# A change to a kernel

A Trainium2 kernel in Tile. Each change is traced through the code before it is run; then its result is given, and at the end why.

## The inputs

From the reference program:

~~~python
D_MODEL = 1024
BATCH = 1
SEQ = 2048
DEPTH = 1
DEC_BATCH = 8
DEC_SEQ = 16
PAST_LEN = 256
CHUNK = 64
MIX_WIDTH = D_MODEL
HG_WIDTH = MIX_WIDTH // 2
HG_HEAD_DIM = 128
HG_HEADS = HG_WIDTH // HG_HEAD_DIM
ATT_WIDTH = MIX_WIDTH - HG_WIDTH
ATT_HEAD_DIM = 64
ATT_HEADS = ATT_WIDTH // ATT_HEAD_DIM
LEFT_CHUNKS = 8
ATT_REACH = LEFT_CHUNKS * CHUNK
BAND = ATT_REACH + CHUNK
REL_CLIP = 128
N_REL = 2 * REL_CLIP + 1
D_FF = 4 * D_MODEL
IN_WIDTH = 4 * HG_WIDTH + 3 * ATT_WIDTH
SPLITS = [HG_WIDTH, 2 * HG_WIDTH, 3 * HG_WIDTH, 4 * HG_WIDTH,
          4 * HG_WIDTH + ATT_WIDTH, 4 * HG_WIDTH + 2 * ATT_WIDTH]
EPS = 1e-6
NEG = -1e30
kernel_name = 'hymba_hgrn2_chunkband_stream_step'
_drawn_inputs = setup_inputs
def setup_inputs(seed: int = 0) -> dict:
    key = jax.random.key(seed)
    ks = jax.random.split(key, 16)
    n = lambda k, shape, s: (jax.random.normal(k, shape, jnp.float32) * s)
    att_cache_len = min(ATT_REACH, PAST_LEN)
    return {
        'x_prompt': n(ks[0], (BATCH, SEQ, D_MODEL), 1.0),
        'x_sample': n(ks[1], (DEC_BATCH, DEC_SEQ, D_MODEL), 1.0),
        'state_hgrn': n(ks[2], (DEPTH, DEC_BATCH, HG_HEADS, HG_HEAD_DIM, HG_HEAD_DIM), 0.5),
        'cache_k': n(ks[3], (DEPTH, DEC_BATCH, att_cache_len, ATT_HEADS, ATT_HEAD_DIM), 1.0),
        'cache_v': n(ks[4], (DEPTH, DEC_BATCH, att_cache_len, ATT_HEADS, ATT_HEAD_DIM), 1.0),
        'lb_param': n(ks[5], (DEPTH, HG_WIDTH), 0.5),
        'norm1_g': 1.0 + n(ks[6], (DEPTH, D_MODEL), 0.1),
        'w_in': n(ks[7], (DEPTH, D_MODEL, IN_WIDTH), D_MODEL ** -0.5),
        'hg_norm_g': 1.0 + n(ks[8], (DEPTH, HG_WIDTH), 0.1),
        'rel_bias': n(ks[9], (DEPTH, ATT_HEADS, N_REL), 0.5),
        'att_norm_g': 1.0 + n(ks[10], (DEPTH, ATT_WIDTH), 0.1),
        'w_out': n(ks[11], (DEPTH, MIX_WIDTH, D_MODEL), MIX_WIDTH ** -0.5),
        'norm2_g': 1.0 + n(ks[12], (DEPTH, D_MODEL), 0.1),
        'w_up': n(ks[13], (DEPTH, D_MODEL, D_FF), D_MODEL ** -0.5),
        'w_down': n(ks[14], (DEPTH, D_FF, D_MODEL), 0.5 * D_FF ** -0.5),
        'final_norm_g': 1.0 + n(ks[15], (D_MODEL,), 0.1),
    }
def setup_inputs(seed=0):
    import zlib
    import numpy as np
    out = dict(_drawn_inputs(seed))
    spreads = {}
    factors = {}
    for name, (base, spread) in spreads.items():
        noise = np.random.default_rng([zlib.crc32(name.encode()), seed]).standard_normal(out[name].shape)
        drawn = base * np.exp(spread * noise) if base else spread * noise
        out[name] = __import__('jax').numpy.asarray(drawn.astype(out[name].dtype))
    for name, factor in factors.items():
        out[name] = (out[name] * factor).astype(out[name].dtype)
    return out
~~~

## The kernel

This version passes the check below. Parts that the changes do not touch are left out, as marked.

~~~python
from contextlib import ExitStack
import concourse.bass as bass
import concourse.tile as tile
from concourse import mybir
from concourse.masks import make_identity
from concourse._compat import with_exitstack
F32 = mybir.dt.float32
F32R = mybir.dt.float32r
BF16 = mybir.dt.bfloat16
U8 = mybir.dt.uint8
AF = mybir.ActivationFunctionType
ALU = mybir.AluOpType
PSUM = bass.MemoryType.PSUM
DRAM = bass.MemoryType.DRAM
P = 128
D = 1024
KT = D // P
NPT = 16
NTT = 17
HGH = 4
AH = 8
DFF = 4096
EPS = 1e-6
BIG = 1e30
WC = 256
GROUPS = [[0, 1, 16], [2, 3, 4], [5, 6, 7], [8, 9, 10], [11, 12, 13], [14, 15]]
GROUPS_M = [list(range(0, 5)), list(range(5, 11)), list(range(11, 17))]
TODO = [("p", 0), ("p", 1)]
for _g in range(2, len(GROUPS)):
    TODO += [("p", _g), ("o", range(3 * _g - 6, 3 * _g - 3))]
TODO.append(("o", range(12, 14)))
NV = 10
HN = KT * P * max(len(x) for x in GROUPS_M)
def splits(n):
    k = -(-n // 512)
    s = n // k
    return [(i * s, s) for i in range(k)]
LAG1, LAG = 18.0, 36.0
class Ctx:
    pass
def consts(c, pool):
    nc = c.nc
    c.ident = pool.tile([P, P], F32, name="ident")
    make_identity(nc, c.ident)
# ... lines 45 to 51 stand in the diff
    n = a.shape[-1]
    t = pool.tile([P, n], F32, name=name)
    c.nc.sync.dma_start(out=t, in_=a.broadcast_to([P, n]))
    return t
def gain_rows(c, t, a, ps_pool, tag):
    nc = c.nc
    n = a.shape[-1]
    nc.sync.dma_start(out=t[0:1, :], in_=a)
    def spread():
        for o in range(0, n, 512):
            ps = ps_pool.tile([P, 512], F32, tag=tag, name="grow_ps")
            nc.tensor.matmul(ps, c.ones[0:1, :], t[0:1, o:o + 512], start=True, stop=True)
            nc.scalar.copy(t[:, o:o + 512], ps)
    return spread
def rsq(c, ss, n, width, key="", r=None):
    nc = c.nc
    if r is None:
        r = c.small.tile([P, 8], F32, tag="r" + key, name="r", bufs=4)
    nc.gpsimd.tensor_scalar(out=r[:, :n], in0=ss, scalar1=1.0 / width, scalar2=EPS,
                            op0=ALU.mult, op1=ALU.add)
# ... lines 72 to 79 left out
def rows(c, prompt, sample, t):
    return prompt[t * P:(t + 1) * P, :] if t < NPT else sample
def transpose_split(c, src, hi, lo, col, nk=KT):
    nc = c.nc
    for k0 in range(0, nk, 4):
        ps = c.ps_tx.tile([P, 4, P], F32, tag=c.ps_tx_tag, name="tx")
# ... lines 86 to 95 left out
def weave(a, na, b, nb):
    done = [0.0, 0.0]
# ... lines 98 to 100 left out
    while any(live):
# ... lines 102 to 116 left out
        else:
            done[i] += w
            idle = 0
            yield w
def run(gen):
    for w in gen:
        assert w is not None
class HT:
    def __init__(self, c, tiles):
        self.c, self.tiles, self.next, self.ld = c, tiles, 0, []
        self.hi, self.lo = c.hT
    def ready(self):
        return True
    def pre(self, n=1):
        while n and len(self.ld) < len(self.tiles) and self.ready():
            self.ld.append(self.load(self.tiles[len(self.ld)]))
            n -= 1
    def add(self):
        j = self.next
        if j == len(self.tiles) or not self.ready():
            return
        self.next += 1
        self.pre(j + 1 - len(self.ld))
        self.put(self.ld[j], slice(j * P, (j + 1) * P))
# ... lines 141 to 154 stand in the diff
    def put(self, x, col):
        c, nc = self.c, self.c.nc
        xT, rb = x
        ps = c.ps_tx.tile([P, 4, P], F32, tag=c.ps_tx_tag, name="rT")[:, 0, :]
        nc.tensor.matmul(ps, rb, c.ident, start=True, stop=True)
        nc.vector.tensor_tensor(out=xT, in0=xT, in1=ps[:, None, :].broadcast_to([P, KT, P]), op=ALU.mult)
# ... lines 161 to 168 stand in the diff
    for t in list(tiles) + [None]:
        if x is not None:
            token_scale(c, last, x)
        if t is not None:
            last, x = t, c.xst.tile([P, D], F32, tag="x", name="x")
            c.nc.scalar.dma_start(out=x, in_=rows(c, c.x_prompt, c.x_sample, t))
        yield
class OT(HT):
    def __init__(self, c, tiles, ready=lambda: True):
        super().__init__(c, tiles)
        self.ready = ready
    def load(self, t):
        c = self.c
        og = c.xin.tile([P, D], F32, tag="x", name="og")
        c.nc.sync.dma_start(out=og, in_=c.og[t * P:(t + 1) * P, :])
        return og
    def put(self, og, col):
        transpose_split(self.c, og, self.hi, self.lo, col.start)
def wpools(c, s, bufs, raws, xs):
    c.xin = s.enter_context(c.tc.tile_pool(reuse_waits="tile", name="xin", bufs=xs))
    c.junk = s.enter_context(c.tc.tile_pool(reuse_waits="tile", name="junk", bufs=1))
    c.wraw = s.enter_context(c.tc.tile_pool(reuse_waits="tile", name="wraw", bufs=raws))
    c.wsp = s.enter_context(c.tc.tile_pool(reuse_waits="tile", name="wsp", bufs=bufs))
RAW, PIECE, NPIECE = 1024, 512, 8
class W:
    def __init__(self, c, w, ncol=WC, pool=None):
        nc = c.nc
        self.p = []
        self.kp = kp = PIECE // ncol
        for r0 in range(0, w.shape[1], RAW):
            raw = c.wraw.tile([P, RAW], F32, tag="wraw", name="wraw")
            nc.sync.dma_start(out=raw, in_=w[:, r0:r0 + RAW])
            for o in range(0, RAW, PIECE):
                self.p.append(tuple(x.rearrange("p (k c) -> p k c", k=kp)
                                    for x in wsplit(c, raw[:, o:o + PIECE], pool)))
    def hi(self, k, s):
# ... lines 205 to 248 stand in the diff
    for gi in range(len(GROUPS_M)):
        for i in range(DFF // 512):
            if not gi or (gi == len(GROUPS_M) - 1 and i == DFF // 512 - 1):
# ... lines 252 to 263 stand in the diff
        while at < len(srcs) and cur + used + srcs[at][0] <= NPIECE:
            ahead.append((srcs[at][0], srcs[at][1]()))
            used += srcs[at][0]
            at += 1
    ahead.append((srcs[0][0], srcs[0][1]()))
    used, at = srcs[0][0], 1
    yield None
    while ahead:
        n, w = ahead.pop(0)
# ... lines 273 to 275 left out
def mm3(c, ps, pairs, parts=1):
    nc = c.nc
    n = len(pairs)
    for i, (lh, ll, rh, rl) in enumerate(pairs):
        nc.tensor.matmul(ps, lh, rh, start=(i == 0), stop=False)
        nc.tensor.matmul(ps, lh, rl, start=False, stop=False)
        nc.tensor.matmul(ps, ll, rh, start=False, stop=(i == n - 1))
        if (i + 1) % (n // parts) == 0 and i + 1 < n:
            yield
PARTS = 2
Y1, Y2 = 1.7, 1.7
def proj_fm(c, w, hT, n, parts=PARTS):
    hi, lo = hT.hi, hT.lo
# ... lines 289 to 291 left out
            ps = c.ps_mm.tile([P, 512], F32, tag="mm", name="mm")[:, :cn]
# ... lines 293 to 296 left out
def proj_tm(c, w, hT, js, parts=PARTS):
    hi, lo = hT.hi, hT.lo
    full = slice(0, WC)
    for j in js:
        ts = slice(j * P, (j + 1) * P)
        ps = c.ps_mm.tile([P, 512], F32, tag="mm", name="mm")[:, :WC]
        for _ in mm3(c, ps, [(hi[:, k, ts], lo[:, k, ts], w.hi(k, full), w.lo(k, full)) for k in range(KT)], parts):
            yield j, None
        yield j, ps
def fm_cost(cs):
    return 0.01 * (cs.stop - cs.start) / PARTS
TM_COST = 2.6 / PARTS
def lower_bound(c, pool):
# ... lines 310 to 314 left out
    row = c.small.tile([P, P], F32, tag="rb", name="rb", bufs=3)[0:4, :]
    nc.sync.dma_start(out=row, in_=c.lb_param.rearrange("o (h p) -> (o h) p", p=P))
    ps = c.ps_tx.tile([P, 4, P], F32, tag=c.ps_tx_tag, name="lbT")[:, 0, :4]
    nc.tensor.transpose(ps, row, c.ident[0:4, 0:4])
# ... lines 319 to 321 left out
    nc.vector.tensor_tensor(out=a, in0=a, in1=mx, op=ALU.subtract)
    nc.scalar.activation(e, a, AF.Exp)
    nc.vector.reciprocal(a, e)
    nc.vector.tensor_tensor(out=e, in0=e, in1=a, op=ALU.mult)
    nc.vector.tensor_tensor(out=c.lb, in0=e, in1=e, op=ALU.subtract)
    nc.vector.tensor_scalar(out=c.lb1, in0=c.lb, scalar1=-1.0, scalar2=1.0, op0=ALU.mult, op1=ALU.add)
def hgrn_proj(c, gs, start):
    nc = c.nc
    hT = start
    GMAX = max(len(x) for x in GROUPS) * P
    flat = c.qf
    b = c.h0p.tile([P, HN], F32, tag="h_lo", name="bias")
    c.bias = b[:, :AH * 640].rearrange("p (h k) -> p h k", h=AH)
    c.oa = b[:, AH * 640:AH * 640 + D]
# ... lines 336 to 363 stand in the diff
                    for x in (2 * o, 2 * o + HGH * GMAX))
        for ch in range(2):
            w = next(c.ws)
            for f, cs, ps in proj_fm(c, w, hT, n):
                if ps is None:
                    yield fm_cost(cs)
# ... lines 370 to 376 stand in the diff
                yield fm_cost(cs)
        if 1 <= gi <= 4:
            att_bias(c, 2 * gi - 2, 2)
        for ch in range(2):
            w = next(c.ws)
            for f, cs, ps in proj_fm(c, w, hT, n):
# ... lines 383 to 407 stand in the diff
    c.hT0 = hT
def hgrn_tile(c, g, j, t, seq):
    nc = c.nc
    sample = t == NPT
    ts = slice(j * P, (j + 1) * P)
    q, f = g.q[:, :, ts], g.f[:, :, ts]
    top = 16 if sample else P
    qp = c.hw.tile([P, HGH, P], F32, tag="qp", name="qp")
    ks = c.hw.tile([P, HGH, P], F32, tag="ks", name="ks")
    tp = c.hw.tile([P, HGH * P], F32, tag="tp", name="tp")
    sc = c.hw.tile([P, HGH, P], F32, tag="sc", name="sc")
    nc.vector.tensor_tensor(out=qp, in0=q, in1=f, op=ALU.mult)
    nc.scalar.activation(ks, f, AF.Copy, bias=1.0, scale=-1.0)
    ps = c.ps_sc.tile([P, HGH, P], F32, tag=f"sc{seq % 2}", name="ps_sc")
    for h in range(HGH):
        nc.tensor.matmul(ps[:, h, :], ks[:, h, :], q[:, h, :], start=True, stop=True)
    nc.vector.tensor_tensor(out=sc, in0=ps, in1=c.ident[:, None, :].broadcast_to([P, HGH, P]), op=ALU.mult)
# ... lines 425 to 427 left out
        ps = c.ps_sc.tile([P, HGH, P], F32, tag=f"sc{seq % 2}", name="ps_sc")
# ... lines 429 to 462 left out
    v, gate = g.v[j], g.gate[j]
    ps = c.ps_st.tile([P, HGH, P], F32, tag="st", name="ps_kt")
# ... lines 465 to 468 left out
    po = c.ps_o.tile([P, HGH, P], F32, tag="o", name="ps_o")
    vv = v.rearrange("p (h d) -> p h d", h=HGH)
    if not sample:
        first = t == 0
# ... lines 473 to 511 left out
    ss = c.small.tile([P, 4], F32, tag="ss4", name="ss4", bufs=4)
    junk = c.junk.tile([P, P], BF16, tag="junkh", name="junk")
    for h in range(HGH):
        nc.scalar.activation(junk, po[:, h, :], AF.Square, accum_out=ss[:, h:h + 1])
    r = rsq(c, ss, 4, 128, "h")
    ob = c.ob.tile([P, 512], F32, tag="ob", name="ob")
    for h in range(HGH):
        hs = slice(h * P, (h + 1) * P)
        nc.vector.scalar_tensor_tensor(out=ob[:, hs], in0=po[:, h, :], scalar=r[:, h:h + 1], in1=gate[:, hs],
                                       op0=ALU.mult, op1=ALU.mult)
# ... lines 522 to 524 left out
def phase_hgrn(c):
    tc, nc = c.tc, c.nc
    with ExitStack() as s:
        def pool(name, bufs, **k):
            return s.enter_context(tc.tile_pool(reuse_waits="tile", name=name, bufs=bufs, **k))
        cp = pool("h_const", 1)
        c.xst = pool("h_xst", 1)
        c.smp = pool("h_smp", 1)
        c.sig = pool("h_sig", 2)
# ... lines 534 to 555 stand in the diff
        nc.sync.dma_start(out=mf, in_=c.m_lev)
        nc.vector.tensor_copy(c.lmask.rearrange("p l (h t) -> p l h t", h=HGH),
                              mf.rearrange("p (l t) -> p l t", l=5)[:, :, None, :].broadcast_to([P, 5, HGH, 64]))
        c.brow = cp.tile([P, 8], F32, name="brow")
        nc.sync.dma_start(out=c.brow, in_=c.m_row)
        c.qm = [cp.tile([P, 4 * 144], F32, name=f"qm{i}") for i in range(2)]
        for x in c.qm:
            nc.gpsimd.memset(x, 0.0)
        c.hgain = cp.tile([P, 512], F32, name="hgain")
        c.hgain_put = gain_rows(c, c.hgain, c.hg_g, c.ps_tx, c.ps_tx_tag)
        gs = [Ctx() for _ in GROUPS]
        for g in gs:
            g.ready = g.fq = False
        def turn(act):
            while True:
                idle = True
                for x in list(act):
                    w = next(x, 0)
# ... lines 574 to 576 left out
                    if w is not None:
# ... lines 578 to 608 left out
def att_group(c, g, tiles):
    nc = c.nc
    tiles = [t for t in tiles if t < NPT]
    oT = c.ob.tile([P, 3, 4, P], F32, tag="oT", name="oT", bufs=1)
    rs = [c.small.tile([P, AH], F32, tag=f"rsum{j}", name="rs") for j in range(len(tiles))]
    for ft in range(4):
        while g.nk <= ft or (ft >= 2 and not g.nv):
            yield None
        poT = c.ps_po.tile([P, 4, P], F32, tag="po", name="ps_oT")
        q, ql = g.q[ft]
        for j, i in enumerate(tiles):
            nk = min(i, 4) + 1
            Wn = nk * P
            k0 = 512 + j * P + P - Wn
# ... lines 623 to 626 left out
            Ss = [c.ps_s.tile([P, 2, 512], F32, tag="S", name="S") for _ in range(2)]
# ... lines 628 to 668 left out
        ps = c.ps_po.tile([P, 4, P], F32, tag="po", name="tr")
# ... lines 670 to 679 left out
    g.fin = True
def att_sample(c, qbd, kraw, vs):
# ... lines 682 to 687 left out
    for b in range(8):
# ... lines 689 to 693 left out
        S = c.ps_smp.tile([P, 512], F32, tag="sp", name="S")
# ... lines 695 to 711 left out
        ps = c.ps_smp.tile([P, 4, P], F32, tag="sp", name="tr")
# ... lines 713 to 717 left out
        po = c.ps_smp.tile([P, 4, P], F32, tag="sp", name="ps_os")[:, :, :32]
# ... lines 719 to 726 left out
    for ft in range(4):
        po = c.ps_smp.tile([P, 8, 32], F32, tag="sp", name="ps_on")
# ... lines 729 to 733 left out
    ps = c.ps_smp.tile([P, 4, P], F32, tag="sp", name="tr")
    for ft in range(4):
        nc.tensor.transpose(ps[:, ft, :], oT[:, ft, :], c.ident)
    o = c.smp.tile([P, 512], F32, tag="oa", name="oa")
    nc.scalar.copy(o, ps.rearrange("p a b -> p (a b)"))
    att_finish(c, o, NPT)
def att_proj(c, gs):
    todo = TODO
    fin = {t: gs[g] for g, ts in enumerate(GROUPS) for t in ts}
# ... lines 743 to 747 left out
    hT, vt = c.hT0, c.vt
    for i, (kind, g) in enumerate(todo):
        nxt = src(i + 1)
        last = i == len(todo) - 1
# ... lines 752 to 755 left out
        hT = nxt
def out_group(c, oT, nxt, pool=None):
    nc = c.nc
    for ch in range(D // WC):
        w = W(c, c.w_out[ch], pool=pool) if pool else next(c.ws)
        cs = slice(ch * WC, (ch + 1) * WC)
# ... lines 762 to 774 left out
    for _, ps in proj_tm(c, w, oT, [j]):
# ... lines 776 to 787 left out
        for _, ps in proj_tm(c, w, hT, [j]):
# ... lines 789 to 791 left out
def att_proj_group(c, gs, gi, vt, hT, nxt):
    nc = c.nc
    GMAX = max(len(x) for x in GROUPS) * P
    g = gs[gi]
    tiles = GROUPS[gi]
# ... lines 797 to 805 left out
    for ch in range(2):
        w = next(c.ws)
        for f, cs, ps in proj_fm(c, w, hT, n):
# ... lines 809 to 823 left out
    for ch in range(2):
        w = next(c.ws)
        for f, cs, ps in proj_fm(c, w, hT, n):
# ... lines 827 to 830 left out
            raw = c.krp.tile([P, GMAX], F32, tag="kraw", name="kraw")[:, :n]
# ... lines 832 to 855 left out
        for _, ps in proj_tm(c, w, hT, [j]):
# ... lines 857 to 867 left out
def phase_att(c):
    tc, nc = c.tc, c.nc
    GMAX = max(len(x) for x in GROUPS) * P
    with ExitStack() as s:
        def pool(name, bufs, **k):
            return s.enter_context(tc.tile_pool(reuse_waits="tile", name=name, bufs=bufs, **k))
# ... lines 874 to 881 left out
        c.ps_mm = pool("a_psmm", 3, space=PSUM)
        c.ps_po = pool("a_pspo", 1, space=PSUM)
        c.ps_tx, c.ps_tx_tag = c.ps_mm, "mm"
# ... lines 885 to 891 left out
        gs = [Ctx() for _ in GROUPS]
# ... lines 893 to 899 left out
def h_tiles(pool, g):
    g.hi, g.lo = (pool.tile([P, HN], F32R, tag=x, name=x).rearrange("p (k n) -> p k n", k=KT)
                  for x in ("h_hi", "h_lo"))
def prepare(c, tiles, g, ready=None, g2=None):
# ... lines 904 to 917 left out
def sample_mixer(c):
    tc, nc = c.tc, c.nc
    with ExitStack() as s:
        c.smp = s.enter_context(tc.tile_pool(reuse_waits="tile", name="s_smp", bufs=1))
# ... lines 922 to 935 left out
    with ExitStack() as s:
        op = s.enter_context(tc.tile_pool(reuse_waits="tile", name="s_oT", bufs=1))
# ... lines 938 to 940 left out
        o.hi, o.lo = (op.tile([P, KT, 3 * P], F32R, name="sT_" + x) for x in ("hi", "lo"))
# ... lines 942 to 945 left out
def prepare_away(c, pool, tiles, hd):
    nc = c.nc
    hd = [x.rearrange("p (k n) -> p k n", k=KT) for x in hd]
    for j, t in enumerate(tiles):
# ... lines 950 to 952 left out
        for k0 in range(0, KT, 4):
            ps = c.ps_tx.tile([P, 4, P], F32, tag=c.ps_tx_tag, name="tx")
            for k in range(4):
                nc.tensor.transpose(ps[:, k, :], x2[:, (k0 + k) * P:(k0 + k + 1) * P], c.ident)
            hi = pool.tile([P, 4, P], F32R, tag="sthi", name="sthi")
            lo = pool.tile([P, 4, P], F32R, tag="stlo", name="stlo")
            nc.scalar.copy(hi, ps)
            nc.vector.tensor_tensor(out=lo, in0=ps, in1=hi.bitcast(F32), op=ALU.subtract)
            for d, x in zip(hd, (hi, lo)):
                nc.sync.dma_start(out=d[:, k0:k0 + 4, j * P:(j + 1) * P], in_=x.bitcast(F32))
        yield 1.0
def fetch(c, g, hd):
    h_tiles(c.h0p, g)
    for k in range(KT):
        for d, x in zip(hd, (g.hi, g.lo)):
            c.nc.sync.dma_start(out=x.bitcast(F32)[:, k, :], in_=d.rearrange("p (k n) -> p k n", k=KT)[:, k, :])
def phase_mlp(c):
    tc, nc = c.tc, c.nc
    GMAX = max(len(g) for g in GROUPS_M) * P
    HALF = GMAX // 2
    full = slice(0, 512)
    top = ExitStack()
    base = top.enter_context(ExitStack())
    def pool(s, name, bufs, **k):
        return s.enter_context(tc.tile_pool(reuse_waits="tile", name=name, bufs=bufs, **k))
    cp = pool(base, "m_const", 1)
    c.ps_mm = pool(base, "m_psmm", 4, space=PSUM)
    c.ps_tx, c.ps_tx_tag = pool(base, "m_pstx", 2, space=PSUM), "tx"
# ... lines 981 to 987 stand in the diff
    def up(wu, g, n, dst, use=None):
        for f, cs, ps in proj_fm(c, wu, g, n, 1):
            u = dst(f, cs)
            nc.scalar.activation(u, ps, AF.Relu)
# ... lines 992 to 1000 stand in the diff
        if then:
            then()
        wd = next(c.ws)
        for j, y in enumerate(ys()):
            for dc, w in enumerate(wd):
                ps = c.ps_mm.tile([P, 512], F32, tag="mm", name="mm")
                list(mm3(c, ps, [at(k, j) + (w.hi(k, full), w.lo(k, full)) for k in range(2)]))
                ysl = y[:, dc * 512:(dc + 1) * 512]
                nc.vector.tensor_tensor(out=ysl, in0=ps, in1=ysl, op=ALU.add)
            yield j
    def group0(g, tiles, nxt):
# ... lines 1012 to 1017 stand in the diff
            def dst(f, cs):
                if not f and not cs.start:
                    st["h"], st["l"] = (pu.tile([P, 2, GMAX], F32R, tag=x, name=x) for x in ("uh", "ul"))
                return pu2.tile([P, 384], F32, tag="u2", name="u2")[:, :cs.stop - cs.start]
            def usplit(f, cs, u):
                h = st["h"][:, f, cs]
                nc.scalar.copy(h, u)
                nc.vector.tensor_tensor(out=st["l"][:, f, cs], in0=u, in1=h.bitcast(F32), op=ALU.subtract)
            def at(k, j):
                ts = slice(j * P, (j + 1) * P)
                return st["h"][:, k, ts], st["l"][:, k, ts]
            def get():
                if not ys:
                    for t in tiles:
                        y = py.tile([P, D], F32, tag="y", name="y")
                        nc.sync.dma_start(out=y, in_=c.x1[t * P:(t + 1) * P, :])
                        ys.append(y)
# ... lines 1035 to 1060 stand in the diff
                    nc.scalar.copy(h, u)
                    nc.vector.tensor_tensor(out=l, in0=u, in1=h.bitcast(F32), op=ALU.subtract)
                    return h, l
                def step(i):
                    a = [[pa.tile([P, 2, HALF], F32, tag=f"a{t}{k}", name="a") for k in range(2)] for t in range(2)]
                    ops = []
                    def use(f, cs, u):
                        if f and not cs.start:
                            ops.append(usplit(a[0][kh]))
                    for kh in range(2):
                        up(next(c.ws), g, GMAX, lambda f, cs: a[cs.start // HALF][kh][:, f, :], use)
                    if i == NF - 1 and nxt:
                        nxt()
                    def comb(out, p, q, op):
                        nc.gpsimd.tensor_tensor(out=out, in0=p, in1=q, op=op)
                    comb(a[0][0], a[0][0], a[1][0], ALU.subtract)
                    comb(a[1][0], a[1][0], a[1][1], ALU.add)
                    ops.append(usplit(a[1][0]))
                    def after(p):
                        if p == 0:
                            ops.append(usplit(a[1][1]))
                        elif p == 1:
                            ops.append(usplit(a[0][0]))
                            comb(a[1][1], a[1][1], a[0][0], ALU.subtract)
                        elif p == 2:
                            ops.append(usplit(a[1][1]))
                            comb(a[0][1], a[0][1], a[1][1], ALU.subtract)
                        elif p == 3:
                            ops.append(usplit(a[0][1]))
                    for p in range(7):
                        w = next(c.ws)
                        h, l = ops[p]
                        for j in range(3):
                            ts = slice(j * P, (j + 1) * P)
                            ps = c.ps_mm.tile([P, 512], F32, tag="mm", name="mm")
                            list(mm3(c, ps, [(h[:, k, ts], l[:, k, ts], w.hi(k, full), w.lo(k, full))
                                             for k in range(2)]))
                            if i:
                                nc.vector.tensor_tensor(out=acc[p][j], in0=ps, in1=acc[p][j], op=ALU.add)
# ... lines 1100 to 1129 stand in the diff
                def use(f, cs, u):
                    if f:
                        st[cs.start // HALF] = usplit(a0[cs.start // HALF])
                def at(k, j):
                    h, l = st[j // 3]
                    ts = slice((j % 3) * P, (j % 3 + 1) * P)
                    return h[:, k, ts], l[:, k, ts]
                for fc in range(2):
                    a0 = [pa.tile([P, 2, HALF], F32, tag=f"a{t}0", name="a") for t in range(2)]
                    for j in plain(g, tiles, lambda: ys, dst, use, at):
                        if fc:
                            if pend:
                                finish(*pend.pop())
                            pend.append((tiles[j], ys[j]))
                    yield 1.0
                finish(*pend.pop())
    h1, h2 = Ctx(), Ctx()
    def side():
        yield from sample_mixer(c)
        with ExitStack() as s:
            yield from prepare_away(c, pool(s, "m_st0", 2), GROUPS_M[1], c.hd[0])
    with base:
        run(weave(group0(c.h0, GROUPS_M[0], lambda: fetch(c, h1, c.hd[0])), 16.0, side(), 26.0))
        w = wino([(h1, GROUPS_M[1], lambda: fetch(c, h2, c.hd[1])), (h2, GROUPS_M[2], None)])
        sp = next(w)
        run(weave(w, 32.0, prepare_away(c, sp, GROUPS_M[2], c.hd[1]), 16.0))
@with_exitstack
def hymba_kernel(ctx, tc, x_prompt, x_sample, state_hgrn, cache_k, cache_v, lb_param, norm1_g, w_in,
                 hg_norm_g, bias_p, bias_s, att_norm_g, w_out, norm2_g, w_up, w_down, final_norm_g,
# ... lines 1159 to 1162 left out
    c.x_prompt, c.x_sample, c.state_in = x_prompt, x_sample, state_hgrn
    c.cache_k, c.cache_v, c.lb_param, c.w_in = cache_k, cache_v, lb_param, w_in
    c.hg_g, c.bias_p, c.bias_s, c.att_g, c.w_out = hg_norm_g, bias_p, bias_s, att_norm_g, w_out
    c.norm2_g, c.w_up, c.w_down, c.final_g, c.xT = norm2_g, w_up, w_down, final_norm_g, x_T
    c.m_lev, c.m_row = m_lev, m_row
    c.y_p, c.y_s, c.o_sp, c.o_kp, c.o_vp, c.o_ss, c.o_ks, c.o_vs = y_p, y_s, o_sp, o_kp, o_vp, o_ss, o_ks, o_vs
    def pool(name, bufs, **k):
        return ctx.enter_context(tc.tile_pool(reuse_waits="tile", name=name, bufs=bufs, **k))
    const = pool("const", 1)
    dram = pool("dram", 1, space=DRAM)
    c.small = pool("small", 2)
    consts(c, const)
    c.og = dram.tile([NTT * P, D], F32, name="og") if dbg is None else dbg
    c.x1 = dram.tile([NTT * P, D], F32, name="x1")
# ... lines 1177 to 1182 stand in the diff
    c.g1 = const.tile([P, KT], F32, name="g1")
    tc.nc.sync.dma_start(out=c.g1, in_=norm1_g)
    wpools(c, ctx, NPIECE, 2, 3)
    c.vt = {}
    with ExitStack() as s:
        c.vp0 = s.enter_context(tc.tile_pool(reuse_waits="tile", name="v0", bufs=3))
        hTp = s.enter_context(tc.tile_pool(reuse_waits="tile", name="hT", bufs=1))
        n = max(len(x) for x in GROUPS) * P
        c.hT = [hTp.tile([P, KT, n], F32R, name="hT_" + x) for x in ("hi", "lo")]
# ... lines 1192 to 1197 left out
_OUTS = [(2048, 1024), (128, 1024), (4, 128, 128), (512, 512), (512, 512),
         (8, 4, 128, 128), (512, 128), (128, 512)]
def _layout(inp):
    import numpy as np
    f = lambda a, *s: np.ascontiguousarray(np.asarray(a)).reshape(*s)
    rb = f(inp["rel_bias"], 8, 257)
    e = np.ascontiguousarray(np.concatenate([np.repeat(rb[:, :1], 511, axis=1), rb[:, :256]], axis=1))
    cut = lambda a, n: f(f(a, 8, 128, n, 256).transpose(2, 1, 0, 3), n, 128, 2048)
    xa = np.concatenate([f(inp["x_prompt"], 2048, 1024), f(inp["x_sample"], 128, 1024)])
# ... lines 1207 to 1232 left out
def kernel(**inputs):
# ... lines 1234 to 1238 left out
    for name, a in _layout(inputs):
        arrays["in_" + name] = a
        args.append(nc.dram_tensor("in_" + name, a.shape, mybir.dt.from_np(a.dtype), kind="ExternalInput").ap())
    for i, shape in enumerate(_OUTS):
        args.append(nc.dram_tensor(f"out_{i}", shape, F32, kind="ExternalOutput").ap())
# ... lines 1244 to 1246 left out
    y_p, y_s, sp, kp, vp, ss, ks, vs = (r[f"out_{i}"] for i in range(len(_OUTS)))
# ... lines 1248 to 1250 left out
~~~

## The check

Each version is built for the chip and then run in the instruction-level simulator with its race detector on. The run must end, and the outputs must be finite and agree with the reference within bounds. A version can fail by a data race, a semaphore race, a deadlock, NaN or inf, wrong values, a read of memory that it has not written, or a refusal by the build. The simulator fills memory that was never written with NaN and refuses most reads of bytes that still belong to an earlier tile. Tile gives a tile its slot at its first write; tiles of one tag take their slots in the order in which the code first writes them, while other ready work may be reordered; a deadlock over slots is found when the kernel is built.

## Change 1, to the kernel above

~~~diff
--- before.py
+++ after.py
@@ -45,7 +45,6 @@
     c.ones = pool.tile([P, P], F32, name="ones")
     nc.gpsimd.memset(c.ones, 1.0)
     c.r1 = pool.tile([P, NTT], F32, name="r1")
-    c.r1_known = set()
     c.mhalf = pool.tile([P, 8], F32, name="mhalf")
     nc.gpsimd.memset(c.mhalf, -0.5)
 def gain_tile(c, pool, name, a):
@@ -141,14 +140,10 @@
         self.pre()
     def load(self, t):
         c, nc = self.c, self.c.nc
-        first = t not in c.r1_known
-        if first:
-            token_scale(c, t, c.xfirst[t])
         xT = c.xin.tile([P, D], F32, tag="x", name="xT")
         nc.sync.dma_start(out=xT, in_=c.xT[t])
         xT = xT.rearrange("p (k t) -> p k t", k=KT)
-        eng = nc.vector if first and t != NPT else nc.gpsimd
-        eng.tensor_tensor(out=xT, in0=xT, in1=c.g1[:, :, None].broadcast_to([P, KT, P]), op=ALU.mult)
+        nc.gpsimd.tensor_tensor(out=xT, in0=xT, in1=c.g1[:, :, None].broadcast_to([P, KT, P]), op=ALU.mult)
         rb = c.small.tile([P, P], F32, tag="rb", name="rb", bufs=3)
         nc.scalar.activation(rb, c.ones, AF.Copy, scale=c.r1[:, t:t + 1])
         return xT, rb
@@ -161,8 +156,35 @@
         h = self.hi[:, :, col]
         nc.scalar.copy(h, xT)
         nc.vector.tensor_tensor(out=self.lo[:, :, col], in0=xT, in1=h.bitcast(F32), op=ALU.subtract)
+class RawHT(HT):
+    def load(self, t):
+        c = self.c
+        xT = c.xin.tile([P, D], F32, tag="x", name="xT")
+        c.nc.sync.dma_start(out=xT, in_=c.xT[t])
+        return xT.rearrange("p (k t) -> p k t", k=KT)
+    def put(self, xT, col):
+        c, nc = self.c, self.c.nc
+        for k in (slice(0, 4), slice(4, 8)):
+            x = xT[:, k, :]
+            nc.vector.tensor_tensor(out=x, in0=x, in1=c.g1[:, k, None].broadcast_to([P, 4, P]), op=ALU.mult)
+            h = self.hi[:, k, col]
+            nc.scalar.copy(h, x)
+            nc.vector.tensor_tensor(out=self.lo[:, k, col], in0=x, in1=h.bitcast(F32), op=ALU.subtract)
+    def put_next(self):
+        j = self.next
+        self.next += 1
+        self.put(self.ld[j], slice(j * P, (j + 1) * P))
+    def scale_rows(self, out):
+        c, nc = self.c, self.c.nc
+        n = len(self.tiles)
+        ps = c.ps_tx.tile([P, 4, P], F32, tag=c.ps_tx_tag, name="rT")
+        for j, t in enumerate(self.tiles):
+            rb = c.small.tile([P, P], F32, tag="rb", name="rb", bufs=3)
+            nc.scalar.activation(rb, c.ones, AF.Copy, scale=c.r1[:, t:t + 1])
+            nc.tensor.matmul(ps[:, j, :], rb, c.ident, start=True, stop=True)
+        self.rows = out
+        nc.scalar.copy(out.rearrange("p (a b) -> p a b", b=P), ps[:, :n, :])
 def token_scale(c, t, x):
-    c.r1_known.add(t)
     rsq(c, sumsq(c, x, D), 1, D, r=c.r1[:, t:t + 1])
 def token_scales(c, tiles):
     x = None
@@ -205,44 +227,66 @@
         return self.p[k // self.kp][0][:, k % self.kp, s]
     def lo(self, k, s):
         return self.p[k // self.kp][1][:, k % self.kp, s]
-class Down:
-    def __init__(self, c, i):
-        self.c = c
+class Quarters:
+    def __init__(self, c, pool, i, k):
+        self.c, self.pool, self.i = c, pool, i
+        self.ks = slice(k * PIECE, (k + 1) * PIECE)
         self.b = []
         for a in range(2):
             for b in range(2):
-                raw = c.wq.tile([P, 1024], F32, tag=f"b{a}{b}", name="wq")
-                c.nc.sync.dma_start(out=raw, in_=c.w_down[2 * i + a, b])
+                raw = pool.tile([P, PIECE], F32, tag=f"b{a}{b}", name="bq")
+                c.nc.gpsimd.dma_start(out=raw, in_=c.w_down[2 * i + a, b][:, self.ks])
                 self.b.append(raw)
-    def sub(self, out, x, y):
-        self.c.nc.gpsimd.tensor_tensor(out=self.b[out], in0=self.b[x], in1=self.b[y], op=ALU.subtract)
-    def parts(self, i):
-        if i == 2:
-            self.sub(0, 1, 0)
-        elif i == 3:
-            self.sub(0, 3, 0)
-            self.sub(2, 0, 2)
-        elif i == 4:
-            self.sub(1, 3, 1)
-        return WS(self.c, self.b[(0, 2, 0, 2, 1, 0, 3)[i]])
+    def sums(self):
+        b = self.b
+        for o, x, y in ((0, 1, 0), (1, 3, 1), (3, 3, 0), (2, 3, 2)):
+            self.c.nc.gpsimd.tensor_tensor(out=b[o], in0=b[x], in1=b[y], op=ALU.subtract)
+    def away(self):
+        for n, x in enumerate((0, 3, 1, 2)):
+            for d, y in zip(self.c.td[self.i][n], wsplit(self.c, self.b[x], self.pool)):
+                self.c.nc.gpsimd.dma_start(out=d[:, self.ks], in_=y.bitcast(F32))
 def wsplit(c, rw, pool=None):
     nc = c.nc
     hi = (pool or c.wsp).tile([P, PIECE], F32R, tag="whi", name="whi")
     lo = (pool or c.wsp).tile([P, PIECE], F32R, tag="wlo", name="wlo")
-    nc.scalar.copy(hi, rw)
-    nc.vector.tensor_tensor(out=lo, in0=rw, in1=hi.bitcast(F32), op=ALU.subtract)
+    h, l = hi, lo
+    if len(rw.shape) == 3:
+        h, l = (x.rearrange("p (c n) -> p c n", c=2) for x in (hi, lo))
+    nc.scalar.copy(h, rw)
+    nc.vector.tensor_tensor(out=l, in0=rw, in1=h.bitcast(F32), op=ALU.subtract)
     return hi, lo
-class WS(W):
-    def __init__(self, c, raw):
+class WT(W):
+    def __init__(self, c, d):
         self.kp = 1
-        self.p = [tuple(x.rearrange("p (k c) -> p k c", k=1) for x in wsplit(c, raw[:, o:o + PIECE]))
-                  for o in range(0, 1024, PIECE)]
+        self.p = []
+        for o in range(0, 1024, PIECE):
+            hi = c.wsp.tile([P, PIECE], F32R, tag="whi", name="whi")
+            lo = c.wsp.tile([P, PIECE], F32R, tag="wlo", name="wlo")
+            for x, y in zip((hi, lo), d):
+                c.nc.sync.dma_start(out=x.bitcast(F32), in_=y[:, o:o + PIECE])
+            self.p.append(tuple(x.rearrange("p (k c) -> p k c", k=1) for x in (hi, lo)))
+class W2(W):
+    def __init__(self, c, w, half):
+        self.kp = 1
+        self.p = []
+        for k0 in range(4 * half, 4 * half + 4, 2):
+            raw = c.wraw.tile([P, RAW], F32, tag="wraw", name="wraw")
+            c.nc.sync.dma_start(out=raw.rearrange("p (c x) -> p c x", c=2),
+                                in_=w[:, :, k0 * WC:(k0 + 2) * WC].rearrange("c p x -> p c x"))
+            r = raw.rearrange("p (c k n) -> p c k n", c=2, k=2)
+            for k in range(2):
+                self.p.append(tuple(x.rearrange("p (k c) -> p k c", k=1) for x in wsplit(c, r[:, :, k, :])))
+W512 = slice(0, 512)
 def wseq(c):
     def one(*a):
         return 4, lambda: W(c, *a)
     def two(fc):
         return 4, lambda: [W(c, c.w_down[fc, 0], 512), W(c, c.w_down[fc, 1], 512)]
-    srcs = [one(c.w_in[i]) for _ in GROUPS for i in (4, 2, 3, 0, 1, 5, 6, 7)]
+    def wide(b, half):
+        return 4, lambda: W2(c, c.w_in[b:b + 2], half)
+    srcs = []
+    for _ in GROUPS:
+        srcs += [wide(4, 0), wide(4, 1)] + [one(c.w_in[i]) for i in (2, 3, 0, 1)] + [wide(6, 0), wide(6, 1)]
     for kind, _ in TODO:
         srcs += [one(c.w_in[i]) for i in (12, 8, 9, 10, 11, 13)] if kind == "p" else \
             [one(c.w_out[i]) for i in range(D // WC)]
@@ -252,12 +296,12 @@
                 for fc in (2 * i, 2 * i + 1):
                     srcs += [one(c.w_up[fc]), two(fc)]
             else:
-                d = {}
-                def first(i=i, d=d):
-                    d[0] = Down(c, i)
-                    return d[0].parts(0)
-                srcs += [one(c.w_up[2 * i]), one(c.w_up[2 * i + 1]), (2, first)]
-                srcs += [(2, lambda x=x, d=d: d[0].parts(x)) for x in range(1, 7)]
+                srcs += [one(c.w_up[2 * i]), one(c.w_up[2 * i + 1])]
+                for x in ((0, 0), (1, 0), 0, 3, 2, 1, (1, 1)):
+                    if isinstance(x, tuple):
+                        srcs.append((2, lambda a=2 * i + x[0], b=x[1]: W(c, c.w_down[a, b], 512)))
+                    else:
+                        srcs.append((2, lambda i=i, x=x: WT(c, c.td[i][x])))
     ahead, used, at = [], 0, 0
     def fill(cur):
         nonlocal at, used
@@ -336,28 +380,45 @@
     for gi, g in enumerate(gs):
         tiles = GROUPS[gi]
         n = len(tiles) * P
-        nxt = None
         g.v = [c.hv.tile([P, 512], F32, tag="v", name="v") for _ in tiles]
-        def tok(w, dst, ch, sig, done, pre=None):
-            for j in range(len(tiles)):
-                if pre:
-                    pre()
-                for _, ps in proj_tm(c, w, hT, [j]):
-                    if ps is None:
+        def r1(j):
+            return c.r1[:, tiles[j]:tiles[j] + 1]
+        def tok(dst, sig, done, pre=None):
+            pss = []
+            for half in range(2):
+                w = next(c.ws)
+                for j in range(len(tiles)):
+                    if not half:
+                        if pre:
+                            pre()
+                        pss.append(c.ps_mm.tile([P, 512], F32, tag="mm", name="mm"))
+                    ps = pss[j]
+                    ts = slice(j * P, (j + 1) * P)
+                    for k in range(4):
+                        kk = 4 * half + k
+                        hi, lo = hT.hi[:, kk, ts], hT.lo[:, kk, ts]
+                        nc.tensor.matmul(ps, hi, w.hi(k, W512), start=(kk == 0), stop=False)
+                        nc.tensor.matmul(ps, hi, w.lo(k, W512), start=False, stop=False)
+                        nc.tensor.matmul(ps, lo, w.hi(k, W512), start=False, stop=(kk == KT - 1))
+                        if k == 1 or (k == 3 and not half):
+                            yield TM_COST
+                    if half:
+                        if sig:
+                            sg = c.sig.tile([P, 512], F32, tag="sig", name="sig")
+                            nc.scalar.activation(sg, ps, AF.Sigmoid, scale=1.0 if gi else r1(j))
+                            nc.gpsimd.tensor_tensor(out=sg, in0=sg, in1=c.hgain, op=ALU.mult)
+                            if gi:
+                                nc.vector.tensor_tensor(out=dst[j], in0=ps, in1=sg, op=ALU.mult)
+                            else:
+                                nc.vector.scalar_tensor_tensor(out=dst[j], in0=ps, scalar=r1(j), in1=sg,
+                                                               op0=ALU.mult, op1=ALU.mult)
+                        else:
+                            nc.scalar.activation(dst[j], ps, AF.Copy, scale=1.0 if gi else r1(j))
                         yield TM_COST
-                        continue
-                    d = dst[j][:, ch * WC:(ch + 1) * WC]
-                    if sig:
-                        sg = c.sig.tile([P, 512], F32, tag="sig", name="sig")[:, :WC]
-                        nc.scalar.activation(sg, ps, AF.Sigmoid)
-                        nc.gpsimd.tensor_tensor(out=sg, in0=sg, in1=c.hgain[:, ch * WC:(ch + 1) * WC], op=ALU.mult)
-                        nc.vector.tensor_tensor(out=d, in0=ps, in1=sg, op=ALU.mult)
-                    else:
-                        nc.scalar.copy(d, ps)
-                    yield TM_COST
-                done.append(j)
-        w = next(c.ws)
-        yield from tok(w, g.v, 0, False, [], pre=hT.add)
+                        done.append(j)
+        yield from tok(g.v, False, [], pre=hT.add)
+        if not gi:
+            hT.scale_rows(c.oa[:, :n])
         scales = token_scales(c, GROUPS[gi + 1] if gi + 1 < len(gs) else [])
         o = 4 * GMAX * (gi % 2)
         g.q, g.f = (flat[:, x:x + HGH * GMAX].rearrange("p (h n) -> p h n", h=HGH)[:, :, :n]
@@ -370,7 +431,11 @@
                     continue
                 h = ch * 2 + f
                 sg = c.sig.tile([P, 512], F32, tag="sig", name="sig")[:, :cs.stop - cs.start]
-                nc.scalar.activation(sg, ps, AF.Sigmoid)
+                if gi:
+                    nc.scalar.activation(sg, ps, AF.Sigmoid)
+                else:
+                    nc.vector.tensor_tensor(out=sg, in0=ps, in1=hT.rows[:, cs], op=ALU.mult)
+                    nc.scalar.activation(sg, sg, AF.Sigmoid)
                 nc.vector.tensor_scalar(out=g.f[:, h, cs], in0=sg, scalar1=c.lb1[:, h:h + 1],
                                         scalar2=c.lb[:, h:h + 1], op0=ALU.mult, op1=ALU.add)
                 next(scales, None)
@@ -383,25 +448,23 @@
                 if ps is None:
                     yield fm_cost(cs)
                     continue
-                nc.scalar.copy(g.q[:, ch * 2 + f, cs], ps)
+                if gi:
+                    nc.scalar.copy(g.q[:, ch * 2 + f, cs], ps)
+                else:
+                    nc.vector.tensor_tensor(out=g.q[:, ch * 2 + f, cs], in0=ps, in1=hT.rows[:, cs], op=ALU.mult)
                 next(scales, None)
                 yield fm_cost(cs)
         g.fq = True
         if not gi:
             c.hgain_put()
-        w = next(c.ws)
-        yield from tok(w, g.v, 1, False, [])
         g.gate = [c.hv.tile([P, 512], F32, tag="gate", name="gate") for _ in tiles]
-        for ch in range(2):
-            w = next(c.ws)
-            if ch:
-                nxt = HT(c, GROUPS[(gi + 1) % len(gs)])
-            fin = []
-            for cost in tok(w, g.gate, ch, True, fin):
-                if nxt and len(fin) > nxt.next:
-                    nxt.add()
-                    cost += 0.5
-                yield cost
+        nxt = HT(c, GROUPS[(gi + 1) % len(gs)])
+        fin = []
+        for cost in tok(g.gate, True, fin):
+            if len(fin) > nxt.next:
+                nxt.add()
+                cost += 0.5
+            yield cost
         g.ready = True
         hT = nxt
     yield from att_v(c, c.vt, GROUPS[0], hT)
@@ -534,22 +597,26 @@
         c.hv = pool("h_v", 7)
         c.hw = pool("h_work", 2)
         c.ob = pool("h_ob", 1)
-        c.ps_mm = pool("h_psmm", 2, space=PSUM)
-        c.ps_tx, c.ps_tx_tag = pool("h_pstr", 2, space=PSUM), "tx"
+        c.ps_mm = pool("h_psmm", 3, space=PSUM)
+        c.ps_tx, c.ps_tx_tag = pool("h_pstr", 1, space=PSUM), "tx"
         c.ps_sc = pool("h_pssc", 1, space=PSUM)
         c.ps_o = pool("h_pso", 1, space=PSUM)
         c.ps_st = pool("h_psst", 1, space=PSUM)
         c.state = cp.tile([P, HGH, P], F32, name="state")
         c.qf = c.h0p.tile([P, HN], F32, tag="h_hi", name="qf")
-        c.xfirst = {}
+        hT = RawHT(c, GROUPS[0])
+        hT.pre()
+        hT.put_next()
+        next(c.ws)
+        x = {}
         for j, t in enumerate(GROUPS[0]):
-            c.xfirst[t] = c.qf[:, j * D:(j + 1) * D]
-            nc.scalar.dma_start(out=c.xfirst[t], in_=rows(c, c.x_prompt, c.x_sample, t))
-        hT = HT(c, GROUPS[0])
-        hT.add()
-        next(c.ws)
-        hT.add()
-        hT.add()
+            x[t] = c.qf[:, j * D:(j + 1) * D]
+            nc.sync.dma_start(out=x[t], in_=rows(c, c.x_prompt, c.x_sample, t))
+            hT.pre()
+        for t in GROUPS[0]:
+            token_scale(c, t, x[t])
+            if hT.next < len(hT.tiles):
+                hT.put_next()
         lower_bound(c, cp)
         c.lmask = cp.tile([P, 5, HGH * 64], U8, name="lmask")
         mf = c.xst.tile([P, D], F32, tag="x", name="mf")[:, :5 * 64]
@@ -981,7 +1048,7 @@
     c.ps_smp = pool(base, "m_pssmp", 2, space=PSUM)
     c.g2 = gain_tile(c, cp, "g2", c.norm2_g)
     gf = gain_tile(c, cp, "gf", c.final_g)
-    pend = []
+    pend, later = [], []
     def finish(t, y):
         norm_rows(c, y, gf, y, "y")
         nc.sync.dma_start(out=rows(c, c.y_p, c.y_s, t), in_=y)
@@ -992,9 +1059,8 @@
             nc.vector.scalar_tensor_tensor(out=u, in0=ps, scalar=0.0, in1=u, op0=ALU.max, op1=ALU.mult)
             if use:
                 use(f, cs, u)
-            for x in pend[:2]:
-                finish(*x)
-            del pend[:2]
+            for x in later.pop(0) if later else ():
+                x()
     def plain(g, tiles, ys, dst, usplit, at, then=None):
         n = len(tiles) * P
         up(next(c.ws), g, n, dst, usplit)
@@ -1012,6 +1078,7 @@
         with ExitStack() as s:
             pu = pool(s, "m_u", 1)
             pu2 = pool(s, "m_u2", 2)
+            pq = pool(s, "m_q", 1)
             py = pool(s, "m_y", len(tiles))
             st = {}
             ys = []
@@ -1035,26 +1102,31 @@
                 return ys
             NF = DFF // WC
             for fc in range(NF):
-                for j in plain(g, tiles, get, dst, usplit, at, nxt if fc == NF - 1 else None):
+                q = Quarters(c, pq, fc // 2, fc % 2)
+                def then():
                     if fc == NF - 1:
-                        pend.append((tiles[j], ys[j]))
+                        nxt()
+                    q.sums()
+                for j in plain(g, tiles, get, dst, usplit, at, then):
+                    pass
+                q.away()
                 yield 1.0
+            later.extend([lambda t=t, y=y: finish(t, y)] for t, y in zip(tiles, ys))
     def wino(gs):
         with ExitStack() as s:
             pa = pool(s, "m_a", 1)
-            po = pool(s, "m_op", 3)
-            c.wq = pool(s, "m_wq", 1)
+            po = pool(s, "m_op", 4)
             sp = pool(s, "m_st", 1)
             pe = pool(s, "m_acc", 1)
             yield sp
             NF = DFF // 512
+            e0, e1, e2 = ([pe.tile([P, 1024], F32, tag=f"e{i}{j}", name=f"e{i}") for j in range(3)] for i in range(3))
+            e3 = [pe.tile([P, 512], F32, tag=f"e3{j}", name="e3") for j in range(3)]
+            L, R = slice(0, 512), slice(512, 1024)
+            acc = [[x[:, y] for x in e] for e, y in
+                   ((e0, L), (e2, L), (e1, R), (e3, L), (e2, R), (e1, L), (e0, R))]
             for g, tiles, nxt in gs:
                 last = g is gs[-1][0]
-                e0, e1, e2 = ([pe.tile([P, 1024], F32, tag=f"e{i}{j}", name=f"e{i}") for j in range(3)] for i in range(3))
-                e3 = [pe.tile([P, 512], F32, tag=f"e3{j}", name="e3") for j in range(3)]
-                L, R = slice(0, 512), slice(512, 1024)
-                acc = [[x[:, y] for x in e] for e, y in
-                       ((e0, L), (e2, L), (e1, R), (e3, L), (e2, R), (e1, L), (e0, R))]
                 def usplit(u):
                     h = po.tile([P, 2, HALF], F32R, tag="uh", name="uh")
                     l = po.tile([P, 2, HALF], F32R, tag="ul", name="ul")
@@ -1100,30 +1172,38 @@
                             else:
                                 nc.scalar.copy(acc[p][j], ps)
                         after(p)
-                def collect():
-                    ys = [None] * 6
-                    for j in range(3):
-                        x1 = []
-                        for t in (tiles[j], tiles[j + 3]):
-                            x1.append(c.xin.tile([P, D], F32, tag="x", name="xr"))
-                            nc.sync.dma_start(out=x1[-1], in_=c.x1[t * P:(t + 1) * P, :])
-                        p1, p2, p5, p4, p7, p6, p3 = (acc[p][j] for p in range(7))
-                        for o, q in ((p6, p1), (p5, p6), (p1, p2), (p3, p5)):
-                            nc.gpsimd.tensor_tensor(out=o, in0=o, in1=q, op=ALU.add)
-                        v = e1[j].rearrange("p (a b) -> p a b", a=2)
-                        nc.gpsimd.tensor_tensor(out=v, in0=v, in1=p7[:, None, :].broadcast_to([P, 2, 512]), op=ALU.add)
-                        nc.gpsimd.tensor_tensor(out=p6, in0=p6, in1=p4, op=ALU.subtract)
-                        for k, y in enumerate((e0[j], e1[j])):
-                            nc.vector.tensor_tensor(out=y, in0=y, in1=x1[k], op=ALU.add)
-                            ys[j + 3 * k] = y
-                    return ys
+                ys = [None] * 6
+                x1 = [None] * 6
+                def add(out, p, q, op=ALU.add, eng=nc.gpsimd):
+                    eng.tensor_tensor(out=out, in0=p, in1=q, op=op)
+                def sums(j, tiles=tiles, x1=x1, ys=ys, last=last):
+                    p1, p2, p5, p4, p7, p6, p3 = (acc[p][j] for p in range(7))
+                    add(p6, p6, p1)
+                    add(p5, p5, p6)
+                    add(p1, p1, p2)
+                    add(p3, p3, p5)
+                    add(p6, p6, p4, ALU.subtract)
+                    for t in (j, j + 3):
+                        x1[t] = c.xin.tile([P, D], F32, tag="x", name="xr")
+                        nc.sync.dma_start(out=x1[t], in_=c.x1[tiles[t] * P:(tiles[t] + 1) * P, :])
+                def close(j, tiles=tiles, x1=x1, ys=ys, last=last):
+                    p7 = acc[4][j]
+                    v = e1[j].rearrange("p (a b) -> p a b", a=2)
+                    add(v, v, p7[:, None, :].broadcast_to([P, 2, 512]), eng=nc.vector)
+                    for t, y in ((j, e0[j]), (j + 3, e1[j])):
+                        ys[t] = y if last else x1[t]
+                        add(ys[t], y, x1[t], eng=nc.vector)
+                def leave(j, tiles=tiles, x1=x1, ys=ys, last=last):
+                    for t in (j, j + 3):
+                        finish(tiles[t], ys[t])
                 for i in range(NF - last):
                     step(i)
                     yield 2.0
-                ys = collect()
+                S, C, F = ([lambda f=f, j=j: f(j) for j in range(3)] for f in (sums, close, leave))
                 if not last:
-                    pend.extend(zip(tiles, ys))
+                    later.extend([[S[0]], [], [C[0], S[1]], [F[0]], [C[1], S[2]], [F[1]], [C[2]], [F[2]]])
                     continue
+                later.extend([[S[0]], [S[1], C[0]], [S[2], C[1]], [C[2]]])
                 st = {}
                 def dst(f, cs):
                     return a0[cs.start // HALF][:, f, :]
@@ -1177,6 +1257,8 @@
     c.sq, c.sk = (dram.tile([4, P, P], F32, name=x) for x in ("sq", "sk"))
     c.sv = dram.tile([P, 512], F32, name="sv")
     c.hd = [[dram.tile([P, HN], F32, name=f"hd{i}{x}") for x in ("hi", "lo")] for i in range(2)]
+    c.td = [[[dram.tile([P, 1024], F32, name=f"t{i}{n}{x}") for x in ("hi", "lo")] for n in range(4)]
+            for i in range(DFF // 512)]
     c.ws = wseq(c)
     c.h0 = Ctx()
     c.h0p = pool("m_h0", 1)
~~~

### Trace

1. Hunks in order.
   - `r1_known` goes; `HT.load` always multiplies on gpsimd.
   - `RawHT` is new: `xin` "x", `hT` hi/lo, `ps_tx`, `rb`, and `rows` placed in `c.oa`.
   - `Down`/`WS` become `Quarters`/`WT`, with DRAM `c.td`. `W2` is new, and `wsplit` takes a 3-D operand.
   - `wseq` is reordered.
   - `tok` keeps one 512-wide PSUM tile per token tile over two weight halves. `f` and `q` use `hT.rows` in group 0.
   - `h_psmm` goes 2→3 and `h_pstr` 2→1. The startup order changes.
   - `pend` is joined by `later`, drained in `up`. `m_q` is added, `m_op` goes 3→4, `m_wq` goes, and the accumulators move out of the group loop. `collect` is cut into `sums`, `close` and `leave`.

2. Weight order. Per group `srcs` gives wide(4,0), wide(4,1), 2, 3, 0, 1, wide(6,0), wide(6,1). The consumer takes two in `tok(g.v…)`, two for `f`, two for `q` and two in `tok(g.gate…)`. They match. `W2` makes two raws with two splits each, 4 pieces, as declared. `raw` holds (c,k,n) = 2×2×256; `r[:, :, k, :]` is [P,2,256] and lands in a 512-wide piece as (c n), so columns 0–255 come from chunk b and 256–511 from b+1. `w.hi(k, W512)` with `kp=1` indexes piece k. For half 1, `k0` is 4 and 6 and `kk=4+k`. Correct.

3. PSUM in the first phase. Banks are 3 (mm) + 1 (tx) + 2 (sc0, sc1) + 1 + 1 = 8. Three `pss` accumulate interleaved. Could one group's `start` clear another's bits? The Trainium skill's PSUM page limits the clear to one bank × quadrant; each [P,512] fp32 tile is its own bank, so no. Start comes only at `kk == 0`, stop at `kk == 7`. Could three held tiles starve the pool? While `tok` holds them it allocates no fourth, and earlier mm tiles are released by evacuations already emitted. The woven `hgrn_tile` lines shown use sc, st and o. Whether its left-out lines use `ps_tx` cannot be told; the printed `ps_tx` users hold one tile and evacuate it.

4. `RawHT` at startup. `pre()` loads tile 0 and `put_next` writes column 0. The loop then calls `pre` three times: tiles 1 and 2 load, and the third call finds `len(self.ld) == 3`. `xin` has 3 slots. The `token_scale` loop puts 1 and 2, and the third trip is skipped. In `tok`, `pre=hT.add` returns since `next == len`. Are all hi/lo columns written before matmuls? Yes, 0, 1 and 2. The `x` rows occupy `qf` 0–3071, later overwritten by g.q (0–1535) and g.f; those writes follow the sumsq reads through the same tile, so Tile orders them.

5. Missing row scale in group 0. v: Copy with `scale=r1(j)`, right since r1 is per token on partitions. Gate: sigmoid(r1·ps), then (ps·r1)·sg, right. f and q have tokens on the free axis and multiply by `hT.rows[:, cs]`. `scale_rows` computes rb.T @ ident = r1[n] in every row; 3 blocks go to one bank, each start/stop without accumulation, so cleared bits do no harm. `c.oa[:, :384]` lies in columns 5120–5503 of 6144, apart from `c.bias`. The call follows the v `tok` and precedes f.

6. r1 for later groups. `HT.load` no longer computes it. `token_scales` for three tiles needs 4 `next` calls. f gives 2×2×1 = 4 (`splits(384)` is one piece) and q 4 more, all before `nxt` is made. For gi = 5 the next is GROUPS[0], whose r1 is known. Closed by `next(scales, None)`.

7. Overwriting hT columns. `nxt.add()` fires when `len(fin) > nxt.next`, after tile j's half-1 matmuls, the last reads of column j. With n=3 it adds 2, and the third comes from `pre=hT.add` at j=0 of the next group. For gi=4 to 5, two tiles, both added. For gi=5 one is added; `att_v` is left out, but the old loop delivered one there too, because `done.append` also came after the last yield.

8. Strassen weights. Old `parts`: p2 = b1−b0, p3 = (b3−p2)−b2, p4 = b3−b1, p5 = b3−p2. New `sums`: b0=b1−b0, b1=b3−b1, b3=b3−b0 (new b0), b2=b3−b2. `away` stores td0=b0, td1=b3, td2=b1, td3=b2. `wseq` takes (0,0), (1,0), 0, 3, 2, 1, (1,1): b00, b10, p2, p3, p4, p5, b11. Identical. fc 0..15 gives i=fc//2 in 0..7 and both 512 halves, so each td is fully written. `WT` reads them only for later groups: at most 8 pieces of lookahead cover the next group's `w_up` before any td, and td is a Tile DRAM tile, so the load waits.

9. `Quarters` slots: bufs=1. fc+1's loads follow `away` of fc in code; b is released by `wsplit`, whi/wlo by the store DMA. Every wait points backward, no cycle. F32R written by DMA through `bitcast(F32)` is the form `fetch` uses.

10. `y` of group 0 is read by `finish` after the `m_y` pool is left. Could new bytes cover it? Counted from one start, pu 12 + pu2 3 + pq 12 KiB puts y at 27–47; wino has pa 0–12, po 12–36, st from 36, accumulators after. Accumulators are first written after eight `up` iterations, and the five finishes are in the first five. po's `ul` slot 1 (27–30) is written in iteration 7, after y0 finished. st may be written by `prepare_away` before y2's finish in code order, depending on left-out weave lines; a release that depends on all accessors makes it wait, and `finish` needs none of it.

11. `later` for group 1: 8 entries; step 0 of group 2 has two `up` calls × 4 iterations = 8. All drained before `nc.scalar.copy(acc[p][j], ps)` overwrites the shared accumulators at i=0. `xin` has 3 slots: S0 takes two, S1 wants two, so x1[4] needs x1[0], released by F0 which comes later in code. Deadlock? F0 needs only C0, x1[0] and x1[3], nothing behind x1[4]; its work may be scheduled past the blocked load. C1 comes after. No cycle. For the last group S1 waits on C0, likewise independent. Four entries end in fc=0's `up`, before `ys()` is read.

12. `sums` against `collect`: p6+=p1, p5+=p6, p1+=p2, p3+=p5, p6−=p4, then p7 on both e1 halves. Among these operations the order of two on p6 differs: p6−=p4 now comes before the p7 addition. `prepare_away` finishes its six tiles about step 6, before `nxt` fetches.

13. Space: wino shrinks (po +6, wq −16 KiB). group0 grows 12 KiB beside `sample_mixer`, whose pools are left out, so no total can be formed.

14. Weighing: no printed line gives a fault. The riskiest access is x1[4] in the three-slot `xin`, closed by F0 depending only on `close(0)`; behind it stand the one `ps_tx` slot and the unseen space. The forecast is a pass.

Verdict before the run: it passes the check (chance of passing: 75 in 100).

### Result

The version passed the check. It also gave the right result on a Trainium2 chip.

## Why change 1 passed

A near version read memory that it had not written, or went out of bounds:

~~~text
RuntimeError: Attempt to read data for sbuf tensor e1_24610 (id: 3527) accessed memory that's potentially conflicting with
  - e1_20178 (line 1125, id: 2898)
~~~

From that version to this one:

~~~diff
--- before.py
+++ after.py
@@ -1121,11 +1121,11 @@
             yield sp
             NF = DFF // 512
+            e0, e1, e2 = ([pe.tile([P, 1024], F32, tag=f"e{i}{j}", name=f"e{i}") for j in range(3)] for i in range(3))
+            e3 = [pe.tile([P, 512], F32, tag=f"e3{j}", name="e3") for j in range(3)]
+            L, R = slice(0, 512), slice(512, 1024)
+            acc = [[x[:, y] for x in e] for e, y in
+                   ((e0, L), (e2, L), (e1, R), (e3, L), (e2, R), (e1, L), (e0, R))]
             for g, tiles, nxt in gs:
                 last = g is gs[-1][0]
-                e0, e1, e2 = ([pe.tile([P, 1024], F32, tag=f"e{i}{j}", name=f"e{i}") for j in range(3)] for i in range(3))
-                e3 = [pe.tile([P, 512], F32, tag=f"e3{j}", name="e3") for j in range(3)]
-                L, R = slice(0, 512), slice(512, 1024)
-                acc = [[x[:, y] for x in e] for e, y in
-                       ((e0, L), (e2, L), (e1, R), (e3, L), (e2, R), (e1, L), (e0, R))]
                 def usplit(u):
                     h = po.tile([P, 2, HALF], F32R, tag="uh", name="uh")
@@ -1177,5 +1177,5 @@
                 def add(out, p, q, op=ALU.add, eng=nc.gpsimd):
                     eng.tensor_tensor(out=out, in0=p, in1=q, op=op)
-                def sums(j):
+                def sums(j, tiles=tiles, x1=x1, ys=ys, last=last):
                     p1, p2, p5, p4, p7, p6, p3 = (acc[p][j] for p in range(7))
                     add(p6, p6, p1)
@@ -1187,5 +1187,5 @@
                         x1[t] = c.xin.tile([P, D], F32, tag="x", name="xr")
                         nc.sync.dma_start(out=x1[t], in_=c.x1[tiles[t] * P:(tiles[t] + 1) * P, :])
-                def close(j):
+                def close(j, tiles=tiles, x1=x1, ys=ys, last=last):
                     p7 = acc[4][j]
                     v = e1[j].rearrange("p (a b) -> p a b", a=2)
@@ -1194,5 +1194,5 @@
                         ys[t] = y if last else x1[t]
                         add(ys[t], y, x1[t], eng=nc.vector)
-                def leave(j):
+                def leave(j, tiles=tiles, x1=x1, ys=ys, last=last):
                     for t in (j, j + 3):
                         finish(tiles[t], ys[t])
~~~

The work of one Winograd group is deferred: `later.extend([[S[0]], [], [C[0], S[1]], ...])` stores closures that run inside `up` during step 0 of the next group. By then the loop `for g, tiles, nxt in gs:` has moved on and rebound its names.

In the near version `e0`…`e3` and `acc` were created inside that loop. Group 1's first deferred `sums(0)` therefore found group 2's `acc`. Its first instruction, `add(p6, p6, p1)`, reads `e1[0]` (p6 is `(e1, L)`) of a tile nothing had written, whose tag slot still held group 1's sums. The message shows that pair: a read of `e1_24610` conflicting with `e1_20178`. That it is exactly this instruction is likely; the message names no instruction.

Two things keep this version right. The accumulators are made once, before the loop, so `acc` and `e1` are the same tiles in both groups. `tiles=tiles, x1=x1, ys=ys, last=last` freezes these four per-group names; `add`, also defined in the loop, does the same thing in both groups. Sharing is safe because the eight entries drain in the 2 × 4 iterations of `up` before `nc.scalar.copy(acc[p][j], ps)` overwrites the sums.

The rule is Python's late binding of closure names, from the code; the simulator's refusal of a stale read comes from the message.

The trace in hindsight. Step 11 decided the most: eight entries against eight `up` iterations, and the drain before `nc.scalar.copy(acc[p][j], ps)`. It took the accumulators as shared but never asked which group's `tiles`, `x1`, `ys` and `last` a deferred closure sees, so the default arguments went unchecked and the near version's fault was not named.

Steps 3 and 7 leaned on left-out lines (`hgrn_tile`, `att_v`); step 10 assumed one common pool start and left-out `weave` lines; step 13 formed no total. The pass settles these for this version: the one `ps_tx` slot, the space and the three-slot `xin`.

To carry over. When work is deferred as closures past a loop iteration, list every name each closure reads and check that it is bound at definition, made before the loop, or rebound to something that does the same thing. Then check that the queue drains before the shared tiles are rewritten.
